# A change to a kernel

A Trainium2 kernel in Tile. Each change is traced through the code before it is run; then its result is given, and at the end why.

## The inputs

From the reference program:

~~~python
D_MODEL = 1024
BATCH = 1
SEQ = 2048
DEPTH = 1
HEAD_DIM = 64
A_Q_HEADS = 8
A_KV_HEADS = 2
A_WINDOW = 128
B_GROUPS = ((128, 1), (512, 4), (2048, 16))
B_HEADS_PER_GROUP = 8
A_WIDTH = A_Q_HEADS * HEAD_DIM
B_WIDTH = B_HEADS_PER_GROUP * HEAD_DIM
N_BRANCHES = 2
N_BUCKETS = 32
MAX_DISTANCE = 1024
REL_HEADS = A_Q_HEADS + len(B_GROUPS) * B_HEADS_PER_GROUP
PROJ_SIZES = (A_WIDTH, A_KV_HEADS * HEAD_DIM, A_KV_HEADS * HEAD_DIM,
              len(B_GROUPS) * B_WIDTH, len(B_GROUPS) * B_WIDTH, len(B_GROUPS) * B_WIDTH,
              A_WIDTH, B_WIDTH, N_BRANCHES * D_MODEL)
IN_WIDTH = sum(PROJ_SIZES)
EPS = 1e-6
NEG_INF = -1e30
kernel_name = "hybrid_gated_window_dilated_attention_block"
_drawn_inputs = setup_inputs
def setup_inputs(seed: int = 0) -> dict:
    key = jax.random.key(seed)
    ks = jax.random.split(key, 16)
    f32 = jnp.float32
    x = jax.random.normal(ks[0], (BATCH, SEQ, D_MODEL), f32)
    norm_gain = 1.0 + 0.02 * jax.random.normal(ks[1], (DEPTH, D_MODEL), f32)
    w_in = jax.random.normal(ks[2], (DEPTH, D_MODEL, IN_WIDTH), f32) * D_MODEL ** -0.5
    q_norm_a = 1.0 + 0.02 * jax.random.normal(ks[3], (DEPTH, HEAD_DIM), f32)
    k_norm_a = 1.0 + 0.02 * jax.random.normal(ks[4], (DEPTH, HEAD_DIM), f32)
    q_norm_b = 1.0 + 0.02 * jax.random.normal(ks[5], (DEPTH, HEAD_DIM), f32)
    k_norm_b = 1.0 + 0.02 * jax.random.normal(ks[6], (DEPTH, HEAD_DIM), f32)
    sink_a = 0.5 * jax.random.normal(ks[7], (DEPTH, A_Q_HEADS), f32)
    rel_bias = 0.5 * jax.random.normal(ks[8], (N_BUCKETS, REL_HEADS), f32)
    w_branch_a = jax.random.normal(ks[9], (DEPTH, A_WIDTH, D_MODEL), f32) * A_WIDTH ** -0.5
    w_branch_b = jax.random.normal(ks[10], (DEPTH, B_WIDTH, D_MODEL), f32) * B_WIDTH ** -0.5
    b_merge = 0.1 * jax.random.normal(ks[11], (DEPTH, N_BRANCHES, D_MODEL), f32)
    w_out = jax.random.normal(ks[12], (DEPTH, D_MODEL, D_MODEL), f32) * D_MODEL ** -0.5
    return {"x": x, "norm_gain": norm_gain, "w_in": w_in, "q_norm_a": q_norm_a,
            "k_norm_a": k_norm_a, "q_norm_b": q_norm_b, "k_norm_b": k_norm_b,
            "sink_a": sink_a, "rel_bias": rel_bias, "w_branch_a": w_branch_a,
            "w_branch_b": w_branch_b, "b_merge": b_merge, "w_out": w_out}
def setup_inputs(seed=0):
    import zlib
    import numpy as np
    out = dict(_drawn_inputs(seed))
    spreads = {}
    factors = {'norm_gain': 8.0,
     'q_norm_a': 8.0,
     'k_norm_a': 8.0,
     'q_norm_b': 8.0,
     'k_norm_b': 8.0,
     'sink_a': 8.0,
     'rel_bias': 3.027,
     'b_merge': 8.0}
    for name, (base, spread) in spreads.items():
        noise = np.random.default_rng([zlib.crc32(name.encode()), seed]).standard_normal(out[name].shape)
        drawn = base * np.exp(spread * noise) if base else spread * noise
        out[name] = jnp.asarray(drawn.astype(out[name].dtype))
    for name, factor in factors.items():
        out[name] = (out[name] * factor).astype(out[name].dtype)
    return out
~~~

## The kernel

This version passes the check below. Parts that the changes do not touch are left out, as marked.

~~~python
from contextlib import ExitStack
import numpy as np
import concourse.bass as bass
import concourse.bass_isa as bass_isa
import concourse.tile as tile
from concourse import mybir
from concourse.masks import make_identity
F32 = mybir.dt.float32
F16 = mybir.dt.float16
I32 = mybir.dt.int32
AF = mybir.ActivationFunctionType
OP = mybir.AluOpType
AX = mybir.AxisListType
PSUM = bass.MemoryType.PSUM
DRAM = bass.MemoryType.DRAM
S = 2048
D = 1024
NT = S // 128
NCH = D // 128
HD = 64
EPS = 1e-6
DIL = (1, 4, 16)
QKE = 2.0 ** -22
PSC = 2.0 ** 14
VSC = 2.0 ** -20
def unit_order():
# ... lines 27 to 33 stand in the diff
    return us
UNITS = unit_order()
NU = len(UNITS)
N_BIAS_A = 384
N_BIAS_B = 256
def block_kernel(tc, x, w_units, w_gate, w_mrg, w_out, gain, qkg, sink, bias_a, bias_b, b_merge, out):
    nc = tc.nc
    V = nc.vector
    A = nc.scalar
    G = nc.gpsimd
    T = nc.tensor
    es = ExitStack()
    cst = es.enter_context(tc.tile_pool(name="cst", bufs=1))
    xs = ExitStack()
    xp = xs.enter_context(tc.tile_pool(name="xp", bufs=1, side="right"))
# ... lines 49 to 54 stand in the diff
    idh = cst.tile([128, 128], F16, name="idh")
    V.tensor_copy(idh[:], idf[:])
    XH = xp.tile([128, NCH, S], F16, name="XH")
    XL = xp.tile([128, NCH, S], F16, name="XL")
    def pow2(mx, name):
        m = sm.tile([128, 1], F32, name="pw_m")
        V.tensor_scalar(m[:], mx, 2.0 ** -14, None, OP.max)
        p = sm.tile([128, 1], F32, name="pw_p")
# ... lines 63 to 70 stand in the diff
    def allmax(mx):
        r = sm.tile([128, 1], F32, name="am")
        G.partition_all_reduce(r[:], mx, 128, bass_isa.ReduceOp.max)
        return r
    wtiles = {}
    def raw_tile():
# ... lines 77 to 122 stand in the diff
    sx, ix = pow2(gmx[:], "x")
    V.tensor_scalar(sx[:], sx[:], 2.0 ** -5, None, OP.mult)
    V.tensor_scalar(ix[:], ix[:], 2.0 ** 5, None, OP.mult)
    V.tensor_scalar(gb[:], gb[:], sx[:], None, OP.mult)
    qg = cst.tile([128, 4, HD], F32, name="qg")
    nc.sync.dma_start(out=qg[:], in_=qkg.broadcast_to([128, 4, HD]))
    GT, ISIG, NSIG = [], [], []
    for b in range(2):
        g = cst.tile([128, HD], F32, name=f"g{b}")
        V.scalar_tensor_tensor(g[:], qg[:, 2 * b, :], -(HD ** -0.5), qg[:, 2 * b + 1, :], OP.mult, OP.mult)
        m = sm.tile([128, 1], F32, name="gm")
# ... lines 134 to 141 stand in the diff
        ISIG.append(isig)
        NSIG.append(nsig)
    snk = cst.tile([128, 8], F32, name="snk")
    nc.sync.dma_start(out=snk[:], in_=sink.broadcast_to([128, 8]))
    nsnk = cst.tile([128, 8], F32, name="nsnk")
# ... lines 147 to 163 stand in the diff
    qt_p = main.enter_context(tc.tile_pool(name="qt", bufs=1, space=PSUM))
    s_p = main.enter_context(tc.tile_pool(name="sp", bufs=2, space=PSUM))
    pt_p = main.enter_context(tc.tile_pool(name="pt", bufs=2, space=PSUM))
    pv_p = main.enter_context(tc.tile_pool(name="pv", bufs=1, space=PSUM))
    def x_tile(t):
        xt = wk.tile([128, D], F32, name="zz")
        nc.sync.dma_start(out=xt[:], in_=x[128 * t:128 * t + 128, :])
        jk = wk.tile([128, D], F16, name="ya")
        ss = sm.tile([128, 1], F32, name="xss")
        A.activation(jk[:], xt[:], AF.Square, accum_out=ss[:])
        a = sm.tile([128, 1], F32, name="xa")
# ... lines 175 to 181 stand in the diff
                cc = 4 * h + c
                T.transpose(ps[:, c, :], xt[:, 128 * cc:128 * cc + 128], idf[:])
            hi = XH[:, 4 * h:4 * h + 4, 128 * t:128 * t + 128]
            A.activation(hi, ps[:], AF.Copy)
            V.tensor_tensor(XL[:, 4 * h:4 * h + 4, 128 * t:128 * t + 128], ps[:], hi, OP.subtract)
    def xview(X, g, r, c, aligned):
        d = DIL[g]
        v = X[:].rearrange("p c (j d) -> p c d j", d=d)[:, :, r, :]
        if aligned:
            return v[:, :, 128 * c:128 * c + 128]
        if c == 0:
            L = S // d
            w = wk.tile([128, NCH, 128], F16, name="xw", bufs=2)
            G.tensor_copy(w[:, :, 0:64], v[:, :, L - 64:L])
            G.tensor_copy(w[:, :, 64:128], v[:, :, 0:64])
            return w
        return v[:, :, 128 * c - 64:128 * c + 64]
    class Unit:
        pass
    def unit_begin(u):
        un = Unit()
        un.kind, un.idx, un.g = UNITS[u]
        un.u = u
        s, inv, wh, wl = wtiles[u][1:5]
# ... lines 206 to 215 stand in the diff
            un.nq, un.nk, un.nv = 4, 1, 1
            un.bias = bp.tile([128, 4, N_BIAS_A], F32, name="ba", bufs=1)
            nc.sync.dma_start(out=un.bias[:], in_=bias_a[un.idx])
            V.tensor_scalar(un.bias[:], un.bias[:], NSIG[0][:], None, OP.mult)
            un.L = S
        else:
            un.nq, un.nk, un.nv = 2, 2, 2
            un.bias = bp.tile([128, 2, N_BIAS_B], F32, name="bb")
            nc.sync.dma_start(out=un.bias[:], in_=bias_b[un.idx, un.g])
            V.tensor_scalar(un.bias[:], un.bias[:], NSIG[1][:], None, OP.mult)
            un.L = S // DIL[un.g]
        un.br = 0 if un.kind == "A" else 1
        un.v = {}
        return un
    def proj(un, r, c, aligned):
        ps = pj_p.tile([128, 384], F32, name="pj")
        i = 0
        xh = xview(XH, un.g, r, c, aligned)
        xl = xview(XL, un.g, r, c, aligned)
        for ch in range(NCH):
            for lhs, rhs in ((xh, un.wh), (xh, un.wl), (xl, un.wh)):
                T.matmul(ps[:], lhsT=lhs[:, ch, :], rhs=rhs[:, ch, :], start=(i == 0), stop=(i == 23))
                i += 1
        return ps
    def norm(un, ps, r, c, aligned):
        nq, nk, nv = un.nq, un.nk, un.nv
        nh = nq + nk
# ... lines 243 to 263 stand in the diff
        A.activation(sp[:, :nh, 0:HD], qn[:, :nh, :], AF.Copy)
        V.tensor_tensor(sp[:, :nh, HD:2 * HD], qn[:, :nh, :], sp[:, :nh, 0:HD], OP.subtract)
        G.tensor_copy(sp[:, nq:nh, 2 * HD:], sp[:, nq:nh, 0:HD])
        pt = qt_p.tile([128, 6, 128], F16, name="qt")
        for h in range(nq):
            T.transpose(pt[:, h, :], sp[:, h, 0:128], idh[:])
        for h in range(nk):
            T.transpose(pt[:, nq + h, :], sp[:, nq + h, 0:128], idh[:])
# ... lines 272 to 308 stand in the diff
        pt = pt_p.tile([128, 4, 128], F32, name="pt")
        for h in range(nh):
            for s in range(ns):
                T.transpose(pt[:, h * ns + s, :], pv[:, h, 128 * s:128 * s + 128], idf[:])
        n = nh * ns
        ph = wk.tile([128, 4, 128], F16, name="ph")
        pl = wk.tile([128, 4, 128], F16, name="pl")
        A.activation(ph[:, :n, :], pt[:, :n, :], AF.Copy, scale=PSC)
        V.scalar_tensor_tensor(pl[:, :n, :], pt[:, :n, :], PSC, ph[:, :n, :], OP.mult, OP.subtract)
        return ph, pl
    def pv_mm(out, ph, pl, i0, segs, vh):
        n = 2 * len(segs)
        k = 0
        for s, vt in enumerate(segs):
            for p in (ph, pl):
                T.matmul(out, lhsT=p[:, i0 + s, :], rhs=vt[:, vh, :], start=(k == 0), stop=(k == n - 1))
                k += 1
    def evac_z(po, nh, zo):
# ... lines 327 to 339 stand in the diff
        if n == 1:
            w0, w1, b0, p0 = 0, 128, 64, 0
            segs = [un.v[(r, 0)]]
        else:
# ... lines 344 to 350 stand in the diff
            pv_mm(po[:, h, :], ph, pl, h * len(segs), segs, h)
        evac_z(po, 2, zout)
    def a_block(un, i, za, b):
        w0, w1 = max(0, 128 * i - 128), min(S, 128 * i + 256)
        b0 = w0 - (128 * i - 128)
# ... lines 356 to 362 stand in the diff
        evac_z(po, 4, za[:, b, 0:256].rearrange("p (h e) -> p h e", e=HD))
    def a_merge(un, za, q):
        j = un.idx
        nm, den = za[:, :, 256:260], za[:, :, 260:264]
        sh = [128, 4, 4]
        n2 = sm.tile(sh, F32, name="am_n")
        V.tensor_tensor(n2[:], nm, nsnk[:, 4 * j:4 * j + 4].unsqueeze(1).to_broadcast(sh), OP.min)
        e1 = sm.tile(sh, F32, name="am_e1")
        V.tensor_tensor(e1[:], n2[:], nm, OP.subtract)
        e2 = sm.tile(sh, F32, name="am_e2")
        V.tensor_tensor(e2[:], n2[:], snk[:, 4 * j:4 * j + 4].unsqueeze(1).to_broadcast(sh), OP.add)
        A.activation(e1[:], e1[:], AF.Exp)
        A.activation(e2[:], e2[:], AF.Exp)
        sd = sm.tile(sh, F32, name="am_sd")
        V.tensor_tensor(sd[:], den, e1[:], OP.mult)
        V.tensor_tensor(sd[:], sd[:], e2[:], OP.add)
        V.reciprocal(sd[:], sd[:])
# ... lines 380 to 385 left out
    def b_merge_q(zz, y, wscs):
        nm = zz[:, :, :, 128:130]
        den = zz[:, :, :, 130:132]
# ... lines 389 to 394 left out
        A.activation(e[:], e[:], AF.Exp)
        ed = sm.tile([128, 3, 2, 2], F32, name="bm_d")
        V.tensor_tensor(ed[:], e[:], den, OP.mult)
        sd = sm.tile(s1, F32, name="bm_s")
        V.tensor_tensor(sd[:], ed[:, 0], ed[:, 1], OP.add)
        V.tensor_tensor(sd[:], sd[:], ed[:, 2], OP.add)
        V.reciprocal(sd[:], sd[:])
        for g in range(3):
            V.scalar_tensor_tensor(e[:, g], e[:, g], wscs[g][:], sd[:], OP.mult, OP.mult)
            zv = zz[:, g, :, 0:128].rearrange("p b (h e) -> p b h e", e=HD)
            G.tensor_tensor(zv, zv, e[:, g].unsqueeze(3).to_broadcast([128, 2, 2, HD]), OP.mult)
        V.tensor_tensor(y, zz[:, 0, :, 0:128], zz[:, 1, :, 0:128], OP.add)
        V.tensor_tensor(y, y, zz[:, 2, :, 0:128], OP.add)
    pmx = {}
    def pre_pass(k):
        raw = raw_tile()
        if k < 3:
# ... lines 412 to 460 stand in the diff
                        zz = wk.tile([128, 3, 2, 132], F32, name="zz")
                        for gg in range(2):
                            nc.sync.dma_start(
                                out=zz[:, 1 + gg],
                                in_=zd[j][gg, 256 * q:256 * q + 256, :].rearrange("(b p) f -> p b f", p=128))
                        if q % 2 == 0:
                            y = wk.tile([128, 4, 128], F32, name="ya")
                    b_block(un, 0, b, zz[:, 0, bb, 0:128].rearrange("p (h e) -> p h e", e=HD),
                            lambda h: (zz[:, 0, bb, 128 + h:129 + h], zz[:, 0, bb, 130 + h:131 + h]))
                    if bb == 1:
                        h = 2 * (q % 2)
# ... lines 472 to 571 stand in the diff
    V.tensor_scalar(bnd[:], bnd[:], 2.0 ** 39, None, OP.mult)
# ... lines 573 to 579 stand in the diff
        for c in range(8):
            A.activation(wh[:, c, 256:384], raw[:, c, 256:384], AF.Copy, scale=rho[c][:])
# ... lines 582 to 588 stand in the diff
        for i in range(2):
            raw = raw_tile()
            rv = raw[:].rearrange("p a b -> p (a b)")[:, :2048].rearrange("p (a b) -> p a b", b=512)
            nc.sync.dma_start(out=rv, in_=w_out[h, :, 4 * i:4 * i + 4, :])
            for k in range(4):
# ... lines 594 to 635 stand in the diff
        for h in range(2):
            if h == 1:
                wo_prep(1)
            for t in range(NT):
                q, tt = divmod(t, 4)
                if h == 0 and tt == 0:
                    m = f3.tile([128, 8, 2, 512], F16, name="mq", bufs=4)
                    for k in range(2):
                        nc.sync.dma_start(out=m[:, :, k, :],
                                          in_=mtd[:, :, k, 512 * q:512 * q + 512].rearrange("c p t -> p c t"))
                    MQ.append(m)
# ... lines 647 to 649 left out
                ps = ps_p.tile([128, 512], F32, name="fps")
                i = 0
                for ch in range(8):
# ... lines 653 to 679 left out
def _layout(x, norm_gain, w_in, q_norm_a, k_norm_a, q_norm_b, k_norm_b, sink_a, rel_bias,
            w_branch_a, w_branch_b, b_merge, w_out):
    w = w_in[0]
    w_units = np.stack([_rows(w[:, _unit_cols(*u)]) for u in UNITS])
    w_gate = np.stack([_rows(w[:, 5376 + 128 * c:5504 + 128 * c]) for c in range(8)])
    wb = np.concatenate([w_branch_a[0], w_branch_b[0]], axis=0)
    w_mrg = np.stack([
        _rows(np.concatenate([w[:, 6400 + 128 * c:6528 + 128 * c], w[:, 7424 + 128 * c:7552 + 128 * c],
                              wb[:, 128 * c:128 * c + 128]], axis=1)) for c in range(8)])
    wo = np.stack([_rows(w_out[0][:, 512 * h:512 * h + 512]) for h in range(2)])
    tab = np.concatenate([rel_bias, np.full((1, rel_bias.shape[1]), -1e30, np.float32)], axis=0)
    ba = tab[_bias_index(N_BIAS_A, 128, 1)][:, :, :8]
# ... lines 692 to 699 left out
def kernel(**inputs):
# ... lines 701 to 703 left out
    arrays, args = {}, []
    for name, a in zip(_INS, _layout(**{k: np.asarray(v) for k, v in inputs.items()})):
        a = np.ascontiguousarray(a)
        arrays[f"in_{name}_dram"] = a
        args.append(nc.dram_tensor(f"in_{name}_dram", a.shape, mybir.dt.from_np(a.dtype), kind="ExternalInput").ap())
    args.append(nc.dram_tensor("out_0_dram", (S, D), F32, kind="ExternalOutput").ap())
# ... lines 710 to 713 left out
~~~

## The check

Each version is built for the chip and then run in the instruction-level simulator with its race detector on. The run must end, and the outputs must be finite and agree with the reference within bounds. A version can fail by a data race, a semaphore race, a deadlock, NaN or inf, wrong values, a read of memory that it has not written, or a refusal by the build. The simulator fills memory that was never written with NaN and refuses most reads of bytes that still belong to an earlier tile. Tile gives a tile its slot at its first write; tiles of one tag take their slots in the order in which the code first writes them, while other ready work may be reordered; a deadlock over slots is found when the kernel is built.

## Change 1, to the kernel above

~~~diff
--- before.py
+++ after.py
@@ -27,7 +27,7 @@
     us = [("A", 0, 0)]
     for p in range(4):
         us.append(("B", p, 1))
-        if p == 1:
+        if p == 0:
             us.append(("A", 1, 0))
         us.append(("B", p, 2))
         us.append(("B", p, 0))
@@ -49,6 +49,11 @@
     wp = es.enter_context(tc.tile_pool(name="wp", bufs=2))
     sm = es.enter_context(tc.tile_pool(name="sm", bufs=4))
     us = es.enter_context(tc.tile_pool(name="us", bufs=1))
+    ubuf = us.tile([128, 192], F32, name="ubuf")
+    ucount = [0]
+    def ucol():
+        ucount[0] += 1
+        return ubuf[:, ucount[0] - 1:ucount[0]]
     dr = es.enter_context(tc.tile_pool(name="dr", bufs=1, space=DRAM))
     idf = cst.tile([128, 128], F32, name="idf")
     make_identity(nc, idf[:])
@@ -63,8 +68,8 @@
         V.tensor_scalar(p[:].bitcast(I32), m[:].bitcast(I32), 0x7F800000, None, OP.bitwise_and)
         r = sm.tile([128, 1], F32, name="pw_r")
         V.reciprocal(r[:], p[:])
-        s = us.tile([128, 1], F32, name=f"{name}_s")
-        inv = us.tile([128, 1], F32, name=f"{name}_i")
+        s = ucol()
+        inv = ucol()
         V.tensor_scalar(s[:], r[:], 2.0 ** 14, None, OP.mult)
         V.tensor_scalar(inv[:], p[:], 2.0 ** -14, None, OP.mult)
         return s, inv
@@ -77,46 +82,43 @@
         return wp.tile([128, NCH, 384], F32, name="wraw", bufs=1)
     def w_load(u):
         raw = raw_tile()
-        if u < NU:
-            nc.sync.dma_start(out=raw[:], in_=w_units[u])
-        elif u < NU + 3:
-            for k in range(gate_chunks(u)):
-                nc.sync.dma_start(out=raw[:, :, 128 * k:128 * k + 128], in_=w_gate[3 * (u - NU) + k])
-        else:
-            nc.sync.dma_start(out=raw[:], in_=w_mrg[u - NU - 3])
+        src = w_units[u] if u < NU else w_mrg[u - NU]
+        nc.sync.dma_start(out=raw[:], in_=src)
         wtiles[u] = [raw]
-    def gate_chunks(u):
-        return min(3, 8 - 3 * (u - NU))
-    def w_cols(u):
-        return 384 if u < NU else 128 * gate_chunks(u) if u < NU + 3 else 256
-    def absmax4(raw, n):
-        mx = sm.tile([128, 4], F32, name="wmx")
+    def norm_scale(raw, junk, n, name):
+        sq = sm.tile([128, 4], F32, name="wsq")
         for i in range(4):
-            V.tensor_reduce(mx[:, i:i + 1], raw[:, 2 * i:2 * i + 2, :n], AX.XY, OP.max, apply_absolute_value=True)
-        return mx
+            c = slice(2 * i, 2 * i + 2)
+            A.activation(junk[:, c, :n], raw[:, c, :n], AF.Square, accum_out=sq[:, i:i + 1])
+        m = sm.tile([128, 1], F32, name="wm1")
+        V.tensor_reduce(m[:], sq[:], AX.X, OP.add)
+        m = allmax(m[:])
+        V.tensor_scalar(m[:], m[:], 2.0 ** -28, None, OP.max)
+        p = sm.tile([128, 1], F32, name="pw_p")
+        V.tensor_scalar(p[:].bitcast(I32), m[:].bitcast(I32), -0.5, float(0x5F3759DF), OP.mult, OP.add)
+        V.tensor_scalar(p[:].bitcast(I32), p[:].bitcast(I32), 0x7F800000, None, OP.bitwise_and)
+        s = ucol()
+        inv = ucol()
+        V.tensor_scalar(s[:], p[:], 2.0 ** 14, None, OP.mult)
+        V.reciprocal(inv[:], s[:])
+        return s, inv
     def w_scale(u):
         raw = wtiles[u][0]
-        mx = absmax4(raw, w_cols(u))
-        m1 = sm.tile([128, 1], F32, name="wm1")
-        V.tensor_reduce(m1[:], mx[:], AX.X, OP.max)
-        s, inv = pow2(allmax(m1[:])[:], f"u{u}")
-        wtiles[u] += [s, inv]
+        n = 384 if u < NU else 256
+        wh = wp.tile([128, NCH, 384], F16, name="wh")
+        wl = wp.tile([128, NCH, 384], F16, name="wl")
+        s, inv = norm_scale(raw, wl, n, f"u{u}")
+        wtiles[u] += [s, inv, wh, wl]
     def w_split(u, parts=(0, 1, 2, 3)):
-        n = w_cols(u)
-        raw, s, inv = wtiles[u][:3]
-        if len(wtiles[u]) == 3:
-            wh = wp.tile([128, NCH, 384], F16, name="wh")
-            wl = wp.tile([128, NCH, 384], F16, name="wl")
-            wtiles[u] += [wh, wl]
-        wh, wl = wtiles[u][3:5]
+        n = 384 if u < NU else 256
+        raw, s, inv, wh, wl = wtiles[u]
         for i in parts:
             c = slice(2 * i, 2 * i + 2)
             A.activation(wh[:, c, :n], raw[:, c, :n], AF.Copy, scale=s[:])
             V.scalar_tensor_tensor(wl[:, c, :n], raw[:, c, :n], s[:], wh[:, c, :n], OP.mult, OP.subtract)
-    w_load(0)
     main = ExitStack()
-    qk = main.enter_context(tc.tile_pool(name="qk", bufs=1))
-    gb = qk.tile([128, D], F32, name="qk1", bufs=2)
+    qk = main.enter_context(tc.tile_pool(name="qk", bufs=3))
+    gb = qk.tile([128, D], F32, name="qk")
     nc.sync.dma_start(out=gb[:], in_=gain.broadcast_to([128, D]))
     gmx = sm.tile([128, 1], F32, name="gmx")
     V.tensor_reduce(gmx[:], gb[:], AX.X, OP.max, apply_absolute_value=True)
@@ -134,8 +136,8 @@
         V.tensor_reduce(m[:], g[:], AX.X, OP.max, apply_absolute_value=True)
         s, i = pow2(m[:], f"g{b}")
         V.tensor_scalar(g[:], g[:], s[:], 2.0 ** -14, OP.mult, OP.mult)
-        isig = us.tile([128, 1], F32, name=f"is{b}")
-        nsig = us.tile([128, 1], F32, name=f"ns{b}")
+        isig = ucol()
+        nsig = ucol()
         V.tensor_scalar(isig[:], i[:], 2.0 ** -8, None, OP.mult)
         V.tensor_scalar(nsig[:], s[:], -(2.0 ** 8), None, OP.mult)
         GT.append(g)
@@ -147,17 +149,25 @@
     V.tensor_scalar(nsnk[:], snk[:], -1.0, None, OP.mult)
     bmt = cst.tile([128, 16], F32, name="bmt")
     nc.sync.dma_start(out=bmt[:], in_=b_merge)
-    def rsqrt(a, r, n):
+    def rsqrt(a, r, n, pool=False):
         y = sm.tile([128, 8], F32, name="rs_y")
         t = sm.tile([128, 8], F32, name="rs_t")
         yv, tv = y[:, :n], t[:, :n]
         V.tensor_scalar(yv.bitcast(I32), a.bitcast(I32), -0.5, float(0x5F3759DF), OP.mult, OP.add)
         for i in range(3):
+            if pool:
+                G.tensor_tensor(tv, yv, yv, OP.mult)
+                G.tensor_tensor(tv, tv, a, OP.mult)
+                G.tensor_scalar(tv, tv, -0.5, 1.5, OP.mult, OP.add)
+                G.tensor_tensor(r if i == 2 else yv, tv, yv, OP.mult)
+                continue
             V.tensor_tensor(tv, yv, yv, OP.mult)
             V.scalar_tensor_tensor(tv, tv, -0.5, a, OP.mult, OP.mult)
             V.scalar_tensor_tensor(r if i == 2 else yv, tv, 1.5, yv, OP.add, OP.mult)
     zd = [dr.tile([2, S, 132], F32, name=f"zd{p}") for p in range(4)]
     ytd = [dr.tile([128, S], F32, name=f"ytd{c}") for c in range(8)]
+    gtd = [dr.tile([128, S], F32, name=f"gtd{c}") for c in range(8)]
+    ymx = us.tile([128, 32], F32, name="ymx")
     wk = main.enter_context(tc.tile_pool(name="wk", bufs=2))
     bp = main.enter_context(tc.tile_pool(name="bp", bufs=2))
     pj_p = main.enter_context(tc.tile_pool(name="pj", bufs=2, space=PSUM))
@@ -175,7 +185,8 @@
         V.tensor_scalar(a[:], ss[:], 1.0 / D, EPS, OP.mult, OP.add)
         r = sm.tile([128, 1], F32, name="xr")
         rsqrt(a[:], r[:], 1)
-        V.scalar_tensor_tensor(xt[:], xt[:], r[:], gb[:], OP.mult, OP.mult)
+        G.tensor_scalar(xt[:], xt[:], r[:], None, OP.mult)
+        G.tensor_tensor(xt[:], xt[:], gb[:], OP.mult)
         for h in range(2):
             ps = pt_p.tile([128, 4, 128], F32, name="pt")
             for c in range(4):
@@ -206,10 +217,10 @@
         un.wh, un.wl = wh, wl
         sig = sm.tile([128, 1], F32, name="sig")
         V.tensor_tensor(sig[:], s[:], sx[:], OP.mult)
-        un.eps = us.tile([128, 1], F32, name=f"eps{u}")
+        un.eps = ucol()
         V.tensor_tensor(un.eps[:], sig[:], sig[:], OP.mult)
         V.tensor_scalar(un.eps[:], un.eps[:], EPS * QKE, None, OP.mult)
-        un.wsc = us.tile([128, 1], F32, name=f"wsc{u}")
+        un.wsc = ucol()
         V.tensor_tensor(un.wsc[:], inv[:], ix[:], OP.mult)
         V.tensor_scalar(un.wsc[:], un.wsc[:], 2.0 ** 6, None, OP.mult)
         if un.kind == "A":
@@ -243,21 +254,23 @@
         w = nh * HD
         psq = ps[:, :w].rearrange("p (h e) -> p h e", e=HD)
         psv = ps[:, w:w + nv * HD].rearrange("p (h e) -> p h e", e=HD)
-        sq = wk.tile([128, 5, HD], F32, name="sq")
-        A.activation(sq[:, :nh, :], psq, AF.Square)
-        if aligned or c:
+        rw = wk.tile([128, 5, HD], F32, name="rw", bufs=4)
+        A.activation(rw[:, :nh, :], psq, AF.Copy)
+        if aligned or c or un.kind == "A":
             vt = wk.tile([128, 2, 128], F16, name="vt", bufs=8)
         else:
             vt = wk.tile([128, 2, 128], F16, name="vw")
         A.activation(vt[:, :nv, 0:HD], psv, AF.Copy, scale=VSC)
         V.scalar_tensor_tensor(vt[:, :nv, HD:128], psv, VSC, vt[:, :nv, 0:HD], OP.mult, OP.subtract)
+        sq = wk.tile([128, 5, HD], F32, name="qn")
+        A.activation(sq[:, :nh, :], rw[:, :nh, :], AF.Square)
         ss = sm.tile([128, 8], F32, name="qss")
         V.tensor_reduce(ss[:, :nh], sq[:, :nh, :], AX.X, OP.add)
         V.tensor_scalar(ss[:, :nh], ss[:, :nh], QKE / HD, un.eps[:], OP.mult, OP.add)
         rr = sm.tile([128, 8], F32, name="qr")
-        rsqrt(ss[:, :nh], rr[:, :nh], nh)
-        qn = wk.tile([128, 5, HD], F32, name="qn")
-        V.tensor_tensor(qn[:, :nh, :], psq, rr[:, :nh].unsqueeze(2).to_broadcast([128, nh, HD]), OP.mult)
+        rsqrt(ss[:, :nh], rr[:, :nh], nh, pool=True)
+        qn = rw
+        V.tensor_tensor(qn[:, :nh, :], rw[:, :nh, :], rr[:, :nh].unsqueeze(2).to_broadcast([128, nh, HD]), OP.mult)
         G.tensor_tensor(qn[:, :nq, :], qn[:, :nq, :],
                         GT[un.br][:].unsqueeze(1).to_broadcast([128, nq, HD]), OP.mult)
         sp = wk.tile([128, 5, 3 * HD], F16, name="spl")
@@ -272,37 +285,92 @@
             T.transpose(pt[:, nq + nk + h, :], sp[:, nq + h, HD:HD + 128], idh[:])
         un.v[(r, c)] = vt
         ns = nq + 2 * nk
-        L, qkt = un.L, un.qkt
-        if aligned:
-            pieces = [(128 * c, 0, 128)]
-        elif c == 0:
-            pieces = [(L - 64, 0, 64), (0, 64, 64)]
-        else:
-            pieces = [(128 * c - 64, 0, 128)]
-        for pos, c0, n in pieces:
-            V.tensor_copy(qkt[:, :nq, pos:pos + n], pt[:, :nq, c0:c0 + n])
-            A.activation(qkt[:, nq:ns, pos:pos + n], pt[:, nq:ns, c0:c0 + n], AF.Copy)
-    def softmax_block(un, heads, w0, w1, q0, b0, p0, width, kslot, stat):
+        for h0, h1, dst, c0, n in un.place(r, c):
+            A.activation(dst, pt[:, h0:h1, c0:c0 + n], AF.Copy)
+    class Segments:
+        def __init__(self, un):
+            self.un = un
+            self.A = un.kind == "A"
+            self.kw = 768 if self.A else 640
+            self.k0 = 128 if self.A else 64
+            self.t = {}
+            self.wrap = None
+        def seg(self, r, s):
+            if (r, s) not in self.t:
+                un = self.un
+                t = qk.tile([128, 3584], F16, name="qk")
+                nq, nk = un.nq, 2 * un.nk
+                q = t[:, :512 * nq].rearrange("p (h w) -> p h w", h=nq)
+                k = t[:, 512 * nq:512 * nq + self.kw * nk].rearrange("p (h w) -> p h w", h=nk)
+                self.t[(r, s)] = (q, k)
+                if self.wrap is not None and s == 3:
+                    G.tensor_copy(q[:, :, 448:512], self.wrap[:, 0:2, :])
+                    G.tensor_copy(k[:, :, 512:576], self.wrap[:, 2:6, :])
+            return self.t[(r, s)]
+        def place(self, r, c):
+            un = self.un
+            nq, ns = un.nq, un.nq + 2 * un.nk
+            L = un.L
+            if self.A:
+                pieces = [(128 * c, 0, 128)]
+            elif c == 0:
+                pieces = [(0, 64, 64)]
+                if L > 512:
+                    self.wrap = wk.tile([128, 6, 64], F16, name="wrap")
+                    yield 0, 6, self.wrap[:], 0, 64
+                else:
+                    pieces.append((L - 64, 0, 64))
+            else:
+                pieces = [(128 * c - 64, 0, 128)]
+            for pos, c0, n in pieces:
+                for p0 in range(pos, pos + n, 64):
+                    if p0 > pos and p0 // 512 == (p0 - 64) // 512:
+                        continue
+                    w = min(pos + n, (p0 // 512 + 1) * 512) - p0
+                    q, _ = self.seg(r, p0 // 512)
+                    o = p0 % 512
+                    yield 0, nq, q[:, :, o:o + w], c0 + p0 - pos, w
+                for s in range(-(-L // 512)):
+                    a, b = max(pos, 512 * s - self.k0), min(pos + n, 512 * s + 512 + self.k0)
+                    if a < b:
+                        _, k = self.seg(r, s)
+                        o = a - (512 * s - self.k0)
+                        yield nq, ns, k[:, :, o:o + b - a], c0 + a - pos, b - a
+        def qk(self, r, i, w0, w1):
+            q, k = self.t[(r, i // 4)]
+            o = 512 * (i // 4) - self.k0
+            q0 = 128 * (i % 4)
+            return (lambda h: q[:, h, q0:q0 + 128]), (lambda h: k[:, h, w0 - o:w1 - o])
+    class Single:
+        def __init__(self, un):
+            self.t = {}
+        def place(self, r, c):
+            self.t[r] = qk.tile([128, 6, 128], F16, name="qk2")
+            yield 0, 6, self.t[r][:], 0, 128
+        def qk(self, r, i, w0, w1):
+            t = self.t[r]
+            return (lambda h: t[:, h, :]), (lambda h: t[:, 2 + h, w0:w1])
+    def softmax_block(un, heads, r, i, w0, w1, b0, p0, width, kslot, stat):
         W = w1 - w0
-        qkt = un.qkt
+        qa, ka = un.place_obj.qk(r, i, w0, w1)
         nh = len(heads)
         sps = s_p.tile([128, 512], F32, name="s")
         sv = sps[:, :nh * W].rearrange("p (h w) -> p h w", h=nh)
-        for i, h in enumerate(heads):
+        for j, h in enumerate(heads):
             ks = kslot(h)
             for v in range(2):
-                T.matmul(sv[:, i, :], lhsT=qkt[:, h, q0:q0 + 128], rhs=qkt[:, ks[v], w0:w1],
+                T.matmul(sv[:, j, :], lhsT=qa(h), rhs=ka(ks[v]),
                          start=(v == 0), stop=(v == 1))
-        pr = wk.tile([128, 512], F32, name="pr", bufs=2)
+        pr = wk.tile([128, 512], F32, name="pr", bufs=3)
         pv = pr[:, :nh * width].rearrange("p (h w) -> p h w", h=nh)
         if W < width:
             z0 = 0 if p0 else W
             G.memset(pv[:, :, z0:z0 + width - W], 0.0)
-        for i, h in enumerate(heads):
+        for j, h in enumerate(heads):
             nm, den = stat(h)
-            V.tensor_tensor_reduce(out=pv[:, i, p0:p0 + W], in0=sv[:, i, :], in1=un.bias[:, h, b0:b0 + W],
+            V.tensor_tensor_reduce(out=pv[:, j, p0:p0 + W], in0=sv[:, j, :], in1=un.bias[:, h, b0:b0 + W],
                                    scale=ISIG[un.br][:], scalar=3.0e38, op0=OP.add, op1=OP.min, accum_out=nm)
-            A.activation(pv[:, i, p0:p0 + W], pv[:, i, p0:p0 + W], AF.Exp, bias=nm, scale=-1.0, accum_out=den)
+            A.activation(pv[:, j, p0:p0 + W], pv[:, j, p0:p0 + W], AF.Exp, bias=nm, scale=-1.0, accum_out=den)
         return pv
     def p_transpose(pv, nh, segs):
         ns = len(segs)
@@ -327,13 +395,46 @@
         zl = wk.tile([128, 4, HD], F32, name="zl")
         A.activation(zl[:, :nh, :], po[:, :nh, HD:128], AF.Copy)
         V.tensor_tensor(zo, po[:, :nh, 0:HD], zl[:, :nh, :], OP.add)
+    gw = {}
+    def g_prep(c):
+        raw = raw_tile()
+        nc.sync.dma_start(out=raw[:, :, :128], in_=w_gate[c])
+        gh = wk.tile([128, NCH, 128], F16, name="gh")
+        gl = wk.tile([128, NCH, 128], F16, name="gl")
+        s, inv = norm_scale(raw, gl, 128, f"gw{c}")
+        A.activation(gh[:], raw[:, :, :128], AF.Copy, scale=s[:])
+        V.scalar_tensor_tensor(gl[:], raw[:, :, :128], s[:], gh[:], OP.mult, OP.subtract)
+        ih = ucol()
+        V.tensor_scalar(ih[:], inv[:], ix[:], 0.5, OP.mult, OP.mult)
+        gw[c] = (gh, gl, ih)
+    def g_step(c, q):
+        gh, gl, ih = gw[c]
+        ps = pj_p.tile([128, 512], F32, name="pj")
+        tproj(ps, gh, gl, 0, q)
+        th = wk.tile([128, 512], F32, name="yo", bufs=3)
+        A.activation(th[:], ps[:], AF.Tanh, scale=ih[:])
+        V.scalar_tensor_tensor(th[:], th[:], 1.0, ps[:], OP.add, OP.mult)
+        G.tensor_scalar(th[:], th[:], ih[:], None, OP.mult)
+        nc.sync.dma_start(out=gtd[c][:, 512 * q:512 * q + 512], in_=th[:])
+    def tproj(ps, wh, wl, c0, q, nch=NCH, XHt=XH, XLt=XL, ch0=0):
+        i = 0
+        n = 3 * nch
+        ts = slice(512 * q, 512 * q + 512)
+        for ch in range(ch0, ch0 + nch):
+            for w, xx in ((wh, XHt), (wh, XLt), (wl, XHt)):
+                T.matmul(ps[:], lhsT=w[:, ch, c0:c0 + 128], rhs=xx[:, ch, ts], start=(i == 0), stop=(i == n - 1))
+                i += 1
     def y_store(yt, chunk, q):
+        ts = slice(512 * q, 512 * q + 512)
+        o = wk.tile([128, 512], F32, name="yo", bufs=3)
+        nc.sync.dma_start(out=o[:], in_=gtd[chunk][:, ts])
         ps = pt_p.tile([128, 4, 128], F32, name="pt")
         for b in range(4):
             T.transpose(ps[:, b, :], yt(b), idf[:])
-        o = wk.tile([128, 512], F32, name="yo")
-        V.tensor_copy(o[:], ps[:].rearrange("p a b -> p (a b)"))
-        nc.sync.dma_start(out=ytd[chunk][:, 512 * q:512 * q + 512], in_=o[:])
+        V.tensor_tensor(o[:], ps[:].rearrange("p a b -> p (a b)"), o[:], OP.mult)
+        k = 4 * chunk + q
+        V.tensor_reduce(ymx[:, k:k + 1], o[:], AX.X, OP.max, apply_absolute_value=True)
+        nc.sync.dma_start(out=ytd[chunk][:, ts], in_=o[:])
     def b_block(un, r, i, zout, stat):
         L = un.L
         n = L // 128
@@ -344,7 +445,7 @@
             w0, w1 = max(0, 128 * i - 64), min(L, 128 * i + 192)
             b0 = p0 = w0 - (128 * i - 64)
             segs = [un.v[(r, i)], un.v[(r, (i + 1) % n)]]
-        pv = softmax_block(un, (0, 1), w0, w1, 128 * i, b0, p0, 128 * len(segs), lambda h: (2 + h, 4 + h), stat)
+        pv = softmax_block(un, (0, 1), r, i, w0, w1, b0, p0, 128 * len(segs), lambda h: (h, 2 + h), stat)
         ph, pl = p_transpose(pv, 2, segs)
         po = pv_p.tile([128, 4, 128], F32, name="pv")
         for h in range(2):
@@ -356,7 +457,7 @@
         segs = [un.v[(0, c)] for c in range(w0 // 128, w1 // 128)]
         po = pv_p.tile([128, 4, 128], F32, name="pv")
         for h in range(4):
-            pv = softmax_block(un, (h,), w0, w1, 128 * i, b0, 0, w1 - w0, lambda h: (4, 5),
+            pv = softmax_block(un, (h,), 0, i, w0, w1, b0, 0, w1 - w0, lambda h: (0, 1),
                                lambda h: (za[:, b, 256 + h:257 + h], za[:, b, 260 + h:261 + h]))
             ph, pl = p_transpose(pv, 1, segs)
             pv_mm(po[:, h, :], ph, pl, 0, segs, 0)
@@ -412,49 +513,38 @@
             n = min(3, 8 - 3 * k)
             for i in range(n):
                 nc.sync.dma_start(out=raw[:, :, 128 * i:128 * i + 128], in_=w_mrg[3 * k + i, :, :, 256:384])
-            mx = absmax4(raw, 128 * n)
-            for nm, c in (("a", slice(0, 2)), ("b", slice(2, 4))):
-                pre_max(nm, mx[:, c])
+            for nm, c in (("a", slice(0, 4)), ("b", slice(4, 8))):
+                pre_max(nm, raw[:, c, :128 * n], AX.XY)
         else:
             h, i = divmod(k - 3, 2)
             rv = raw[:].rearrange("p a b -> p (a b)")[:, :2048]
             nc.sync.dma_start(out=rv.rearrange("p (a b) -> p a b", b=512), in_=w_out[h, :, 4 * i:4 * i + 4, :])
-            m = sm.tile([128, 1], F32, name="pm1")
-            V.tensor_reduce(m[:], rv, AX.X, OP.max, apply_absolute_value=True)
-            pre_max("o", m[:])
-    def pre_max(nm, mx):
+            pre_max("o", rv, AX.X)
+    def pre_max(nm, v, ax):
         m = sm.tile([128, 1], F32, name="pm2")
-        V.tensor_reduce(m[:], mx, AX.X, OP.max)
+        V.tensor_reduce(m[:], v, ax, OP.max, apply_absolute_value=True)
         if nm in pmx:
             V.tensor_tensor(pmx[nm][:], pmx[nm][:], m[:], OP.max)
         else:
-            pmx[nm] = us.tile([128, 1], F32, name=f"pmx_{nm}")
+            pmx[nm] = ucol()
             V.tensor_copy(pmx[nm][:], m[:])
-    def run_unit(un, tick):
+    def steps(un):
         kind, j, g = UNITS[un.u]
         if kind == "A":
-            un.qkt = qk.tile([128, 6, S], F16, name="qkb")
-            if un.u == 0:
-                x_tile(0)
-                x_tile(1)
             za = None
             for c in range(NT):
-                if un.u == 0 and c + 2 < NT:
-                    x_tile(c + 2)
                 norm(un, proj(un, 0, c, True), 0, c, True)
-                tick()
                 for b in ready(c, NT):
                     if b % 4 == 0:
                         za = wk.tile([128, 4, 264], F32, name="zz")
                     a_block(un, b, za, b % 4)
                     if b % 4 == 3:
                         a_merge(un, za, b // 4)
+                yield
         elif g == 0:
-            un.qkt = qk.tile([128, 6, S], F16, name="qkb")
             zz = y = None
             for c in range(NT):
                 norm(un, proj(un, 0, c, False), 0, c, False)
-                tick()
                 for b in ready(c, NT):
                     q, bb = divmod(b, 2)
                     if bb == 0:
@@ -472,100 +562,106 @@
                         b_merge_q(zz, y[:, h:h + 2, :], [wscs[("B", j, gg)] for gg in range(3)])
                         if h:
                             y_store(lambda i: y[:, i, :], 4 + j, q // 2)
+                yield
         else:
             d = DIL[g]
             n = S // d // 128
             for r in range(d):
-                un.qkt = qk.tile([128, 6, 128 * n], F16, name=f"qk{g}", bufs=2 if g == 1 else 3)
                 for c in range(n):
                     norm(un, proj(un, r, c, n == 1), r, c, n == 1)
-                    tick()
                     for b in ready(c, n):
                         z = wk.tile([128, 132], F32, name="z", bufs=3)
                         b_block(un, r, b, z[:, 0:128].rearrange("p (h e) -> p h e", e=HD),
                                 lambda h: (z[:, 128 + h:129 + h], z[:, 130 + h:131 + h]))
                         dst = zd[j][g - 1].rearrange("(j d) f -> d j f", d=d)[r, 128 * b:128 * b + 128, :]
                         nc.sync.dma_start(out=dst, in_=z[:])
+                    yield
     def ready(c, n):
         return ([c - 1] if c else []) + ([c] if c == n - 1 else [])
+    wscs = {}
+    at = {}
+    def add(u, step, f, *args):
+        at.setdefault((u, step), []).append((f, args))
+    for u in range(NU):
+        add(u, 3, w_load, u + 1)
+        add(u, 6, w_scale, u + 1)
+        for k in range(4):
+            add(u, 8 + k, w_split, u + 1, (k,))
+        if 3 <= u < 10:
+            add(u, 13, pre_pass, u - 3)
+    for k, (c, u) in enumerate(((2, 0), (3, 0), (4, 2), (5, 2))):
+        b = 8 * (k % 2)
+        add(u - 1 if u and not b else u, 13 if u and not b else (0, 5)[k % 2], g_prep, c)
+        for q in range(4):
+            add(u, b + 2 * q + 1, g_step, c, q)
+    for c, u in ((6, UNITS.index(("B", 1, 0))), (7, UNITS.index(("B", 2, 0)))):
+        add(u - 1, 14, g_prep, c)
+        for q in range(4):
+            add(u, 3 * q + 2, g_step, c, q)
+    g_prep(0)
+    g_prep(1)
+    w_load(0)
+    for t in range(4):
+        x_tile(t)
     w_scale(0)
     w_split(0)
-    wscs = {}
     for u in range(NU):
         un = unit_begin(u)
         wscs[UNITS[u]] = un.wsc
-        todo = {3: lambda: w_load(u + 1), 6: lambda: w_scale(u + 1)}
-        for k in range(4):
-            todo[8 + k] = lambda k=k: w_split(u + 1, (k,))
-        if u < 7:
-            todo[14] = lambda: pre_pass(u)
-        steps = iter(range(NT))
-        def tick():
-            f = todo.get(next(steps))
-            if f is not None:
-                f()
-        run_unit(un, tick)
+        un.place_obj = (Single if un.kind == "B" and un.g == 2 else Segments)(un)
+        un.place = un.place_obj.place
+        gen = steps(un)
+        for k in range(NT):
+            if u == 0 and k % 4 == 0:
+                q = k // 4
+                g_step(0, q)
+                g_step(1, q)
+                if q < 3:
+                    for t in range(4):
+                        x_tile(4 * q + 4 + t)
+            next(gen)
+            for f, args in at.get((u, k), []):
+                f(*args)
+        next(gen, None)
     main.close()
     fin = ExitStack()
-    yp = fin.enter_context(tc.tile_pool(name="yp", bufs=1))
-    ps_p = fin.enter_context(tc.tile_pool(name="fps", bufs=8, space=PSUM))
+    yp = fin.enter_context(tc.tile_pool(name="yp", bufs=1, reuse_waits="tile"))
+    ps_p = fin.enter_context(tc.tile_pool(name="fps", bufs=8, space=PSUM, reuse_waits="tile"))
+    wo_p = fin.enter_context(tc.tile_pool(name="wo", bufs=1, reuse_waits="tile"))
     YH = yp.tile([128, 8, S], F16, name="YH")
     YL = yp.tile([128, 8, S], F16, name="YL")
     sa, ia = pow2(allmax(pmx["a"][:])[:], "wa")
     sb, ib = pow2(allmax(pmx["b"][:])[:], "wb")
     so, io = pow2(allmax(pmx["o"][:])[:], "wo")
-    def tproj(ps, wh, wl, c0, q, nch=NCH, XHt=XH, XLt=XL, ch0=0):
-        i = 0
-        n = 3 * nch
-        ts = slice(512 * q, 512 * q + 512)
-        for ch in range(ch0, ch0 + nch):
-            for w, xx in ((wh, XHt), (wh, XLt), (wl, XHt)):
-                T.matmul(ps[:], lhsT=w[:, ch, c0:c0 + 128], rhs=xx[:, ch, ts], start=(i == 0), stop=(i == n - 1))
-                i += 1
     ys, yi = {}, {}
-    with tc.tile_pool(name="f1", bufs=2) as f1:
-        for c in range(8):
-            u, k = NU + c // 3, c % 3
-            if k == 0:
-                s, inv, wh, wl = wtiles[u][1:5]
-                ig = us.tile([128, 1], F32, name=f"ig{u}")
-                V.tensor_tensor(ig[:], inv[:], ix[:], OP.mult)
-                w_load(u + 1)
-            if k == 1 or c == 6:
-                w_scale(u + 1)
-                w_split(u + 1)
-            yg = f1.tile([128, S], F32, name="yg")
-            for q in range(4):
-                ts = slice(512 * q, 512 * q + 512)
-                yin = f1.tile([128, 512], F32, name="yin", bufs=3)
-                nc.sync.dma_start(out=yin[:], in_=ytd[c][:, ts])
-                ps = ps_p.tile([128, 512], F32, name="fps")
-                tproj(ps, wh, wl, 128 * k, q)
-                sg = f1.tile([128, 512], F32, name="sg")
-                A.activation(sg[:], ps[:], AF.Sigmoid, scale=ig[:])
-                V.scalar_tensor_tensor(sg[:], ps[:], ig[:], sg[:], OP.mult, OP.mult)
-                V.tensor_tensor(yg[:, ts], sg[:], yin[:], OP.mult)
-            m = sm.tile([128, 1], F32, name="ym")
-            V.tensor_reduce(m[:], yg[:], AX.X, OP.max, apply_absolute_value=True)
-            ys[c], yi[c] = pow2(allmax(m[:])[:], f"y{c}")
-            for q in range(4):
-                ts = slice(512 * q, 512 * q + 512)
-                A.activation(YH[:, c, ts], yg[:, ts], AF.Copy, scale=ys[c][:])
-                V.scalar_tensor_tensor(YL[:, c, ts], yg[:, ts], ys[c][:], YH[:, c, ts], OP.mult, OP.subtract)
+    def y_split(f1, c):
+        m = sm.tile([128, 1], F32, name="ym")
+        V.tensor_reduce(m[:], ymx[:, 4 * c:4 * c + 4], AX.X, OP.max)
+        ys[c], yi[c] = pow2(allmax(m[:])[:], f"y{c}")
+        for q in range(4):
+            ts = slice(512 * q, 512 * q + 512)
+            yg = f1.tile([128, 512], F32, name=f"fg{q % 2}")
+            nc.sync.dma_start(out=yg[:], in_=ytd[c][:, ts])
+            A.activation(YH[:, c, ts], yg[:], AF.Copy, scale=ys[c][:])
+            V.scalar_tensor_tensor(YL[:, c, ts], yg[:], ys[c][:], YH[:, c, ts], OP.mult, OP.subtract)
+    f2s = ExitStack()
+    f2 = f2s.enter_context(tc.tile_pool(name="f2", bufs=2, reuse_waits="tile"))
+    for c in range(8):
+        y_split(f2, c)
     rho, invb = {}, []
-    bnd = us.tile([128, 1], F32, name="bnd")
+    bnd = ucol()
     for k, (s, inv) in enumerate(((sa, ia), (sb, ib))):
-        mi = us.tile([128, 1], F32, name=f"mi{k}")
+        mi = ucol()
         V.tensor_tensor(mi[:], yi[4 * k][:], yi[4 * k + 1][:], OP.max)
         V.tensor_tensor(mi[:], mi[:], yi[4 * k + 2][:], OP.max)
         V.tensor_tensor(mi[:], mi[:], yi[4 * k + 3][:], OP.max)
-        rm = us.tile([128, 1], F32, name=f"rm{k}")
+        rm = ucol()
         V.reciprocal(rm[:], mi[:])
         V.tensor_tensor(rm[:], rm[:], s[:], OP.mult)
         for c in range(4 * k, 4 * k + 4):
-            rho[c] = us.tile([128, 1], F32, name=f"rho{c}")
+            rho[c] = ucol()
             V.tensor_tensor(rho[c][:], rm[:], yi[c][:], OP.mult)
-        iv = us.tile([128, 1], F32, name=f"iv{k}")
+        iv = ucol()
         V.tensor_tensor(iv[:], mi[:], inv[:], OP.mult)
         invb.append(iv)
     V.tensor_tensor(bnd[:], invb[0][:], invb[1][:], OP.add)
@@ -573,7 +669,7 @@
     s_m, i_m = pow2(bnd[:], "m")
     for k in range(2):
         V.tensor_tensor(invb[k][:], invb[k][:], s_m[:], OP.mult)
-    i_o = us.tile([128, 1], F32, name="i_o")
+    i_o = ucol()
     V.tensor_tensor(i_o[:], i_m[:], io[:], OP.mult)
     def br_split(u):
         raw, wh, wl = wtiles[u][0], wtiles[u][3], wtiles[u][4]
@@ -582,7 +678,6 @@
             V.scalar_tensor_tensor(wl[:, c, 256:384], raw[:, c, 256:384], rho[c][:], wh[:, c, 256:384],
                                    OP.mult, OP.subtract)
     mtd = dr.tile([8, 128, 2, S], F16, name="mtd")
-    wo_p = fin.enter_context(tc.tile_pool(name="wo", bufs=1))
     woh = {}
     def wo_prep(h):
         woh[h] = (wo_p.tile([128, NCH, 512], F16, name="woh"), wo_p.tile([128, NCH, 512], F16, name="wol"))
@@ -594,42 +689,42 @@
                 o = woh[h][0][:, 4 * i + k, :]
                 A.activation(o, rv[:, k, :], AF.Copy, scale=so[:])
                 V.scalar_tensor_tensor(woh[h][1][:, 4 * i + k, :], rv[:, k, :], so[:], o, OP.mult, OP.subtract)
-    with tc.tile_pool(name="f2", bufs=2) as f2:
-        br_split(NU + 3)
-        for dc in range(8):
-            u = NU + 3 + dc
-            s, inv, wh, wl = wtiles[u][1:5]
-            im = us.tile([128, 1], F32, name=f"im{dc}")
-            V.tensor_tensor(im[:], inv[:], ix[:], OP.mult)
-            for q in range(4):
-                if dc < 7:
-                    if q == 0:
-                        w_load(u + 1)
-                    elif q == 1:
-                        w_scale(u + 1)
-                    elif q == 2:
-                        w_split(u + 1)
-                    else:
-                        br_split(u + 1)
-                elif q == 0:
-                    wo_prep(0)
-                ts = slice(512 * q, 512 * q + 512)
-                gs = []
-                for k in range(2):
-                    ps = ps_p.tile([128, 512], F32, name="fps")
-                    tproj(ps, wh, wl, 128 * k, q)
-                    g = f2.tile([128, 512], F32, name=f"fg{k}")
-                    A.activation(g[:], ps[:], AF.Sigmoid, bias=bmt[:, 8 * k + dc:8 * k + dc + 1], scale=im[:])
-                    gs.append(g)
-                for k in range(2):
-                    ps = ps_p.tile([128, 512], F32, name="fps")
-                    tproj(ps, wh, wl, 256, q, 4, YH, YL, 4 * k)
-                    V.scalar_tensor_tensor(gs[k][:], ps[:], invb[k][:], gs[k][:], OP.mult, OP.mult)
-                V.tensor_tensor(gs[0][:], gs[0][:], gs[1][:], OP.add)
-                mm = f2.tile([128, 2, 512], F16, name="mm")
-                A.activation(mm[:, 0, :], gs[0][:], AF.Copy)
-                V.tensor_tensor(mm[:, 1, :], gs[0][:], mm[:, 0, :], OP.subtract)
-                nc.sync.dma_start(out=mtd[dc, :, :, ts], in_=mm[:])
+    br_split(NU)
+    for dc in range(8):
+        u = NU + dc
+        s, inv, wh, wl = wtiles[u][1:5]
+        im = ucol()
+        V.tensor_tensor(im[:], inv[:], ix[:], OP.mult)
+        for q in range(4):
+            if dc < 7:
+                if q == 0:
+                    w_load(u + 1)
+                elif q == 1:
+                    w_scale(u + 1)
+                elif q == 2:
+                    w_split(u + 1)
+                else:
+                    br_split(u + 1)
+            elif q == 0:
+                wo_prep(0)
+            ts = slice(512 * q, 512 * q + 512)
+            gs = []
+            for k in range(2):
+                ps = ps_p.tile([128, 512], F32, name="fps")
+                tproj(ps, wh, wl, 128 * k, q)
+                g = f2.tile([128, 512], F32, name=f"fg{k}")
+                A.activation(g[:], ps[:], AF.Sigmoid, bias=bmt[:, 8 * k + dc:8 * k + dc + 1], scale=im[:])
+                gs.append(g)
+            for k in range(2):
+                ps = ps_p.tile([128, 512], F32, name="fps")
+                tproj(ps, wh, wl, 256, q, 4, YH, YL, 4 * k)
+                V.scalar_tensor_tensor(gs[k][:], ps[:], invb[k][:], gs[k][:], OP.mult, OP.mult)
+            V.tensor_tensor(gs[0][:], gs[0][:], gs[1][:], OP.add)
+            mm = f2.tile([128, 2, 512], F16, name="mm")
+            A.activation(mm[:, 0, :], gs[0][:], AF.Copy)
+            V.tensor_tensor(mm[:, 1, :], gs[0][:], mm[:, 0, :], OP.subtract)
+            nc.sync.dma_start(out=mtd[dc, :, :, ts], in_=mm[:])
+    f2s.close()
     xs.close()
     with tc.tile_pool(name="f3", bufs=3, side="right", reuse_waits="tile") as f3:
         MQ = []
~~~

### Trace

1. The diff, hunk by hunk:
 - `unit_order`: the second A unit moves to pair 0.
 - `ubuf` [128,192] and `ucol()` replace the one-column `us` tiles.
 - `norm_scale` replaces absmax. It uses tags wsq, wm1, am and pw_p, with `wl`/`gl` as junk. `w_scale` now creates wh and wl.
 - The `qk` pool has bufs=3 and `gb` sits in tag "qk".
 - `rsqrt` gets a Pool path. `gtd` and `ymx` are new. The gain multiply moves to Pool.
 - `norm` copies to `rw`. `place`, `Segments` and `Single` replace `qkt`.
 - `g_prep`/`g_step` move the gate work into the main loop (tags wraw, gh, gl, pj, yo). `y_store` multiplies by the gate.
 - `run_unit` becomes the generator `steps`, with work hung on `at`.
 - In the tail, `y_split` reloads ytd and `f2` is opened earlier.

2. Does `ucol` run past 192 columns?
 - x, g0 and g1 take 6, isig/nsig 4, and 22 weight tiles 44.
 - 8 `g_prep` calls take 3 each, 24. eps/wsc for 14 units take 28, pmx 3.
 - sa, sb and so take 6, eight y pairs 16, bnd 1, mi/rm/iv 6, rho 8, s_m/i_m 2, i_o 1, im 8.
 - The sum is 157, so the index stays inside, and each column is written before it is read.

3. `norm_scale` numerics. m is the largest partition's sum of squares, so sqrt(m) is at least the largest |w|. p is a power of two near or below 1/sqrt(m), so |w|·s stays near or below 2^14, inside fp16. The squares put in fp16 junk are about 0.03 at most, and the sum goes to fp32 `sq`. The int32 trick is the one `rsqrt` uses. Values are sound.

4. PSUM: pj 2, qt 1, sp 2, pt 2, pv 1 make 8 banks, and `[128,512]` F32 in pj is still one bank.

5. SBUF in bytes per partition:
 - cst 2432, XH/XL 65536, wp 12288+24576=36864, sm about 4096, us 896.
 - qk 3·7168+3·1536=26112, bp 6144+4096=10240.
 - wk: zz 8448, ya 4096, xw 4096, rw 5120, vt 4096, vw 1024, qn 2560, spl 3840, pr 6144, wrap 1536, ph/pl 4096, zl 2048, gh/gl 8192, yo 6144, z 1632; together 63072.
 - The total is about 209248 against about 208 KiB. A few small sm tags are in left-out lines; the printed part fits by about 3.5 KiB.

6. Does `gb` in tag "qk" starve unit 0 of slots? Segment 0 is written at c=0 and segment 1 at c=3 (its keys begin at 384). Segment 2 is written at c=7, and segment 0's last reader is block 3 at c=4. With `gb` holding one slot, segment 2 takes segment 0's. `gb`'s last reader is `x_tile(15)` at k=8, and segment 3 comes at c=11. No cycle there.

7. Names in the classes: inside a method, `qk.tile` resolves to the enclosing pool, not to the method `qk`. That resolves cleanly.

8. The `at` table for k=0 in the gate list, (c,u)=(2,0): b=0. `u and not b` is falsy because u is 0, so `g_prep(2)` is at (0,0) and `g_step(2,q)` at steps 1, 3, 5, 7. For (3,0): b=8, `g_prep(3)` is at (0,5) and its steps are 9, 11, 13, 15.

9. Can `g_prep(2)` get gh and gl slots?
 - wk has bufs=2 and `gh = wk.tile(..., name="gh")` has no override, so there are two slots. `g_prep(0)` and `g_prep(1)` take both before the loop.
 - The last readers of gh(0) are the matmuls of `g_step(0, q)`, called at k=0, 4, 8 and 12. gh(0) and gl(0) are released only after `g_step(0,3)` at k=12.
 - The first write of gl(2) is the Square junk in `norm_scale(raw, gl, ...)`, and that of gh(2) is the Copy after it. Both wait for the matmuls of k=12.

10. Can the scheduler pull `g_step(0,3)` ahead to break the wait?
 - `g_step(2,0)` runs at step 1 in code order. Its `ps = pj_p.tile([128, 512], F32, name="pj")` is first written by `tproj(ps, gh, gl, 0, q)`, which reads gh(2).
 - `g_step(0,3)` at k=12 writes a later tile of the same tag "pj", and tiles of one tag are first written in code order. So the pj tile of `g_step(0,3)` must follow that of `g_step(2,0)`.
 - The cycle: pj tile of `g_step(2,0)` → gh(2) → release of gh(0) → matmuls of `g_step(0,3)` → their pj tile → after the pj tile of `g_step(2,0)`. The unit's own `proj` tiles at steps 2 and on are also pj and stand behind it.
 - Nothing printed opens this.

11. A second place: wraw has bufs=1. `w_load(1)` at (0,3) writes it, and its readers are `w_scale(1)` at 6 and `w_split` at 8–11. `g_prep(3)` at (0,5) asks for the same single slot between them. Its `wsq` tile is written from that raw, while `w_scale(1)` writes the next `wsq` tile and must follow in tag order. Raw(1) is not released until `w_scale(1)` has read it, so this is another cycle. `g_prep(5)` at (2,5) repeats it between `w_load(3)` and `w_scale(3)`.

12. Could the deadlock show as stale data instead? No. A slot is handed over only after a release that depends on all accessors, so the late readers keep the slot and the newcomer waits.

13. The rest, briefly. For group 0, `wrap` is written at c=0 and copied into segment 3 when that is created. `ymx` columns 4·chunk+q are each written in `y_store` before `y_split`. The tail `wh`/`wl` for unit NU come from `w_split(14)` in unit 13, before `br_split(NU)`. No earlier fault is printed.

14. Weighing: both slot cycles follow from code order and buffer counts, so they hold on every schedule. The gh/pj cycle in unit 0 is met first, while the kernel is being built. The numerics and the space sum raise no competing failure. The forecast is a deadlock over slots.

Verdict before the run: it deadlocks (chance of passing: 4 in 100).

### Result

The version deadlocked.

~~~text
DeadlockException: Deadlock detected!
Tile ba_5617 (needed by I-5618, InstDMACopy from kernel.py::229) is waiting for a slot of tag 'ba' (without tag= or offset=, a tile's tag is its name) of pool 'bp' (bufs=1); all of that tag's slots are held by ba_401.
Tile bb_9987 (needed by I-9988, InstDMACopy from kernel.py::235) is waiting for a slot of tag 'bb' (without tag= or offset=, a tile's tag is its name) of pool 'bp' (bufs=2); all of that tag's slots are held by bb_3931, bb_8453.
Tile wraw_1168 (needed by I-1169, InstDMACopy from kernel.py::86) is waiting for a slot of tag 'wraw' (without tag= or offset=, a tile's tag is its name) of pool 'wp' (bufs=1); all of that tag's slots are held by wraw_675.
Tile gl_678 (needed by I-680, InstActivation from kernel.py::92) is waiting for a slot of tag 'gl' (without tag= or offset=, a tile's tag is its name) of pool 'wk' (bufs=2); all of that tag's slots are held by gl_183, gl_205.
Tile zz_1296 (needed by I-1297, InstDMACopy from kernel.py::180) is waiting for a slot of tag 'zz' (without tag= or offset=, a tile's tag is its name) of pool 'wk' (bufs=2); all of that tag's slots are held by zz_1260, zz_763.
If the tiles on a line above must be live at the same time, raise bufs= for their tag or give some of them another tag.
  line 805, in kernel: with tile.TileContext(nc, schedule_with_timeline_sim=True) as tc:
~~~

## Trying a fix

Steps 9 to 11 found it. `gl_678` of `g_prep(2)` waits on `gl_183` and `gl_205` of gates 0 and 1; `wraw_1168` of `w_load(1)` waits on `wraw_675` of `g_prep(2)`. The odd prep at step 5 is the second slip and needs mending too.

~~~diff
--- before.py
+++ after.py
@@ -590,7 +590,7 @@
         if 3 <= u < 10:
             add(u, 13, pre_pass, u - 3)
-    for k, (c, u) in enumerate(((2, 0), (3, 0), (4, 2), (5, 2))):
+    for k, (c, u) in enumerate(((2, 1), (3, 1), (4, 2), (5, 2))):
         b = 8 * (k % 2)
-        add(u - 1 if u and not b else u, 13 if u and not b else (0, 5)[k % 2], g_prep, c)
+        add(u if b else u - 1, 0 if b else 13, g_prep, c)
         for q in range(4):
             add(u, b + 2 * q + 1, g_step, c, q)
~~~

`g_prep(2)` comes at (0,13), after the k=12 gate steps; `g_prep(3)` at (1,0), `g_prep(4)` at (1,13), `g_prep(5)` at (2,0). Each finds a gh/gl slot whose readers precede it, and none falls between `w_load` at 3 and `w_split` at 11. Gates 2 and 3 finish in unit 1, before the second A unit. No space is added. A fault in the tail or a left-out line could still show. Chance of passing: 77 in 100.

The patched version passed the check.

The run confirms that the patched order has no slot cycle; the patched version was not run on a chip. It cures the fault: each prep follows its slots' last readers. It gives up running gates 2 and 3 within unit 0, while the gate work stays in the main loop. Moving those preps later in unit 0, with their steps after them, would also need `g_prep(5)` moved from step 5 of unit 2. No run tested the step 5 move alone.

## Why change 1 failed

The rule is that first writes of one tag keep code order. A newcomer that stands in code before the last reader of the slot it needs therefore deadlocks when that reader must wait, directly or through the order of another tag, for work that needs the newcomer. Before the change the gates ran in the tail, on the units' own weight tiles, with no second user of `wraw` between a load and its split.

The runs do not show a second fault, which follows from the code. A read placed in code before the write of its bytes gets no dependency on that write. At (0, 7) `g_step(2, 3)` reads columns 1536 to 2047 of XH and XL, and `x_tile(12)` to `x_tile(15)` write them at k=8. Moving the step to (1, 7) removes that too.

On a chip. The build stops while the instructions are being ordered, so no program exists and nothing reaches a chip.

The trace in hindsight. Steps 9 and 10 decided it and hold: two slots, last readers at k=12, and pj order. Step 11's second cycle stands by the code, but no run shows it separately. Step 13 passed over a fault that the table of step 8 contains: `g_step(2, 3)` at (0, 7) comes before `x_tile(12)` at k=8, so without the deadlock it would read memory not yet written (not run). The patched version mends this by moving chunk 2 to unit 1, though the try did not name it. Step 5's space total rested partly on left-out small tags; the patch adds no space, and the version passes. Step 6 rightly found no cycle through `gb`.

To carry over. When work is interleaved by a step table, list for each tag its slot count, the step of each holder's last reader and the step of the newcomer's first write. Then check whether a tile of another shared tag, written in code order, places those last readers behind the newcomer. Check also that each moved read still stands in code after the writes of its bytes.
